# A change to a kernel

A Trainium2 kernel in raw Bass. Each change is traced through the code before it is run; then its result is given, and at the end why.

## The inputs

From the reference program:

~~~python
D_MODEL = 1024
BATCH = 1
SEQ = 512
DEPTH = 1
GLA_HEADS = 4
GLA_DK = 128
GLA_DV = 256
GLA_GATE_RANK = 16
GLA_GATE_NORM = 16.0
GLA_CHUNK = 64
SWA_HEADS = 16
SWA_KV_HEADS = 4
SWA_HEAD_DIM = 64
SWA_WINDOW = 128
SWA_BLOCK = 128
ROPE_THETA = 500000.0
ROPE_DIM = SWA_HEAD_DIM // 4
PEER_HEADS = 8
PEER_NKEYS = 128
PEER_EXPERTS = PEER_NKEYS * PEER_NKEYS
PEER_QDIM = 256
PEER_TOPK = 16
PEER_TOKEN_BLOCK = 128
NORM_EPS = 1e-6
GLA_KW = GLA_HEADS * GLA_DK
GLA_VW = GLA_HEADS * GLA_DV
SWA_QW = SWA_HEADS * SWA_HEAD_DIM
SWA_KVW = SWA_KV_HEADS * SWA_HEAD_DIM
IN_SPLITS = (GLA_KW, GLA_KW, GLA_VW, GLA_VW, GLA_GATE_RANK, SWA_QW, SWA_KVW, SWA_KVW, D_MODEL, D_MODEL)
IN_WIDTH = sum(IN_SPLITS)
IN_SPLIT_POINTS = tuple(int(v) for v in np.cumsum(IN_SPLITS)[:-1])
DEPTH_2 = 2
N_MIXERS = 2
GDN_K_HEADS = 8
GDN_V_HEADS = 16
GDN_HEAD_K = 128
GDN_HEAD_V = 128
GDN_CONV = 4
GDN_CHUNK = 64
GDN_QK = GDN_K_HEADS * GDN_HEAD_K
GDN_V = GDN_V_HEADS * GDN_HEAD_V
SC_CONV = 3
def setup_inputs(seed=0):
    out = dict(first_inputs(seed))
    for name, value in second_inputs(seed + 1).items():
        if name != "x":
            out[name + "_2"] = value
    return out
def setup_inputs(seed=0):
    import zlib
    import numpy as np
    out = dict(_drawn_inputs(seed))
    spreads = {}
    factors = {'gla_norm_g': 4.431,
     'q_norm_g': 8.0,
     'k_norm_g': 8.0,
     'attn_sinks': 8.0,
     'norm_ffn_g': 8.0}
    for name, (base, spread) in spreads.items():
        noise = np.random.default_rng([zlib.crc32(name.encode()), seed]).standard_normal(out[name].shape)
        drawn = base * np.exp(spread * noise) if base else spread * noise
        out[name] = __import__('jax').numpy.asarray(drawn.astype(out[name].dtype))
    for name, factor in factors.items():
        out[name] = (out[name] * factor).astype(out[name].dtype)
    return out
~~~

## The kernel

This version passes the check below. Parts that the changes do not touch are left out, as marked.

~~~python
from contextlib import ExitStack
import numpy as np
import concourse.bass as bass
from concourse import mybir
F32 = mybir.dt.float32
F32R = mybir.dt.float32r
U32 = mybir.dt.uint32
ALU = mybir.AluOpType
ACT = mybir.ActivationFunctionType
AX_X = mybir.AxisListType.X
P = 128
T = 512
NT = T // P
D = 1024
KD = D // P
EPS = 1e-6
C = 64
NCH = T // C
GLA_H, GLA_DK, GLA_DV, GLA_R = 4, 128, 256, 16
GLA_COLS = 2 * GLA_DK + 2 * GLA_DV
SWA_H, SWA_KV, HD = 16, 4, 64
GRP = SWA_H // SWA_KV
SWA_COLS = (GRP + 2) * HD
ROPE_HALF = 8
PEER_H, PEER_K, NKEYS = 8, 16, 128
# ... lines 26 to 30 left out
TOP = 224 * 1024 - 128
NEG = -1e30
def mm3(pe, out, lhs, rhs, start, stop):
    (lh, ll), (rh, rl) = lhs, rhs
    pe.matmul(out, lh, rh, start=start, stop=False)
    pe.matmul(out, lh, rl, start=False, stop=False)
    return pe.matmul(out, ll, rh, start=False, stop=stop)
# ... lines 38 to 45 left out
def flat(ap):
    return ap.rearrange("p a b -> p (a b)")
class Phase:
# ... lines 49 to 57 left out
    def sb(self, name, shape, dt=F32):
        return self.ctx.enter_context(self.nc.sbuf_tensor(f"{self.tag}_{name}", shape, dt))
    def psum(self, name="ps"):
        return self.ctx.enter_context(self.nc.psum_tensor(f"{self.tag}_{name}", [P, 8, 512], F32))
    def sem(self, name):
        self.sems.append(self.nc.alloc_semaphore(f"{self.tag}_{name}"))
        return self.sems[-1]
class Ahead:
    def __init__(self, nc, tag, below, shape, src):
        size = int(np.prod(shape[1:])) * 4
        at = TOP - below * 1024
        self.raw = nc.alloc_sbuf_tensor_at(f"{tag}_first_raw", shape, F32, offset=at + 2 * size)
        self.wh = nc.alloc_sbuf_tensor_at(f"{tag}_first_wh", shape, F32R, offset=at)
        self.wl = nc.alloc_sbuf_tensor_at(f"{tag}_first_wl", shape, F32R, offset=at + size)
        self.src = src
        self.raw_in, self.w_hi, self.w_lo = (nc.alloc_semaphore(f"{tag}_first_{n}") for n in ("raw_in", "w_hi", "w_lo"))
class GlaFirst:
    def __init__(self, nc, w_dram, glr_dram):
        self.raw = nc.alloc_sbuf_tensor_at("gla_raw", [P, KD, GLA_COLS], F32, offset=TOP - 24 * 1024)
# ... lines 77 to 80 left out
        self.raw_in, self.glr_in, self.zeroed = (nc.alloc_semaphore(f"gla_first_{n}") for n in ("raw_in", "glr_in", "zeroed"))
class GdnFirst:
    def __init__(self, nc):
# ... lines 84 to 90 stand in the diff
        xn = ph.sb("xn", [P, NT, D])
        gain = ph.sb("gain", [P, KD])
        ss = ph.sb("ss", [P, NT])
# ... lines 94 to 96 left out
        ps = ph.psum()
        gain_in, x_in, squared, mean_ok, root_ok, rstd_ok, scaled, turned, hi_ok, lo_ok = (
            ph.sem(n) for n in ("gain_in", "x_in", "squared", "mean_ok", "root_ok", "rstd_ok", "scaled",
                                "turned", "hi_ok", "lo_ok"))
        with nc.Block() as block:
            @block.sync
            def _(sp):
# ... lines 104 to 107 left out
                if first is not None:
                    sp.dma_start(first.glr[:], first.glr_dram).then_inc(first.glr_in, 16)
                    sp.dma_start(first.raw[:], first.w_dram).then_inc(first.raw_in, 16)
            if first is not None:
                @block.gpsimd
                def _(pool):
                    pool.memset(first.gh[:].bitcast(F32), 0.0).then_inc(first.zeroed, 1)
                    pool.memset(first.gl[:].bitcast(F32), 0.0).then_inc(first.zeroed, 1)
# ... lines 116 to 147 left out
def gla(nc, hh, hl, oa, ident, drams, first, nxt):
    w_dram, glr_dram, gk2_dram, bgk_dram, gain_dram, tri_dram, reset_dram = drams
    with Phase(nc, "gla") as ph:
        weights = [P, KD, GLA_COLS]
        wh = nc.alloc_sbuf_tensor_at("gla_wh", weights, F32R, offset=TOP - 72 * 1024)
        wl = nc.alloc_sbuf_tensor_at("gla_wl", weights, F32R, offset=TOP - 48 * 1024)
        raw, raw_in, gh, gl, glr, glr_in = first.raw, first.raw_in, first.gh, first.gl, first.glr, first.glr_in
# ... lines 155 to 162 left out
        reset = ph.sb("reset", [P, T])
# ... lines 164 to 185 left out
        ps = ph.psum()
        small_in, gain_in = ph.sem("small_in"), ph.sem("gain_in")
        zeroed = ph.sem("zeroed")
# ... lines 189 to 191 left out
        w_hi, w_lo = ph.sem("w_hi"), ph.sem("w_lo")
# ... lines 193 to 204 left out
        with nc.Block() as block:
# ... lines 206 to 234 left out
                def split(h):
                    act.wait_ge(raw_in, 16 * (h + 1))
                    act.activation(wh[:, :, QK], raw[:, :, QK], ACT.Copy).then_inc(w_hi, 1)
                    act.activation(wh[:, :, VR], raw[:, :, VR], ACT.Copy).then_inc(w_hi, 1)
# ... lines 239 to 284 left out
            def _(dve):
                def split(h, part):
                    cols = (QK, VR)[part]
                    dve.wait_ge(w_hi, 2 * h + part + 1)
                    dve.tensor_tensor(wl[:, :, cols], raw[:, :, cols], wh[:, :, cols].bitcast(F32), ALU.subtract).then_inc(w_lo, 1)
# ... lines 290 to 317 left out
                def step(h):
# ... lines 319 to 333 left out
                    for c in range(2):
                        rows = slice(c * C, (c + 1) * C)
# ... lines 336 to 367 left out
            def _(pe):
# ... lines 369 to 384 left out
                def step(h):
# ... lines 386 to 395 left out
                    for bank, col, sem in ((2, 2 * P, v_ok), (4, 2 * P + GLA_DV, r_ok)):
                        if bank == 4:
                            after(pe, og_ok, h * NT)
                        for n in range(NT):
                            for k in range(KD):
                                rows = slice(n * P, (n + 1) * P)
# ... lines 402 to 411 left out
                    for n in range(NT):
                        rows = slice(n * P, (n + 1) * P)
# ... lines 414 to 417 left out
                    for c in range(NS):
                        rows = slice((c % 2) * C, (c % 2 + 1) * C)
# ... lines 420 to 431 left out
def swa_heads(nc, hh, hl, qT, kT, v, ident, drams, first):
    w_dram, qg_dram, kg_dram, cos_dram, sin_dram = drams
    NH = GRP + 1
    with Phase(nc, "sh") as ph:
        raw = first.raw
        wh = [first.wh, ph.sb("wh1", [P, KD, SWA_COLS], F32R)]
        wl = [first.wl, ph.sb("wl1", [P, KD, SWA_COLS], F32R)]
        raw_in, w_hi, w_lo = first.raw_in, first.w_hi, first.w_lo
# ... lines 440 to 447 left out
        ps = ph.psum()
# ... lines 449 to 455 left out
        heads = range(SWA_KV)
        with nc.Block() as block:
# ... lines 458 to 471 left out
                def split(h):
                    act.wait_ge(raw_in, 16 * (h + 1))
                    if h >= 2:
                        act.wait_ge(proj, (h - 1) * NT)
                    act.activation(wh[h % 2][:], raw[:], ACT.Copy).then_inc(w_hi, 1)
# ... lines 477 to 531 left out
            def _(pe):
                def project(h):
                    pe.wait_ge(w_hi, h + 1)
                    pe.wait_ge(w_lo, h + 1)
                    for n in range(NT):
                        if h:
                            pe.wait_ge(pj_ok, (h - 1) * NT + n + 1)
                        rows = slice(n * P, (n + 1) * P)
# ... lines 540 to 553 left out
def swa_attend(nc, hh, hl, qT, kT, v, ob, ga, ident, drams, nxt):
# ... lines 555 to 558 left out
    with Phase(nc, "swa") as ph:
# ... lines 560 to 564 left out
        raw = [ph.sb(f"raw{u}", [P, KD, P]) for u in range(2)]
        wh = [ph.sb(f"wh{u}", [P, KD, P], F32R) for u in range(2)]
        wl = [ph.sb(f"wl{u}", [P, KD, P], F32R) for u in range(2)]
        ps = ph.psum()
# ... lines 569 to 575 left out
        with nc.Block() as block:
# ... lines 577 to 637 left out
            def _(dve):
# ... lines 639 to 667 left out
                for u in range(U):
# ... lines 669 to 679 left out
                    for odd in range(2):
                        rows = slice(odd * HD, (odd + 1) * HD)
# ... lines 682 to 687 left out
            def _(pe):
                def score(u):
# ... lines 690 to 693 left out
                    for s in range(GRP):
                        half = slice((s // 2) * HD, (s // 2 + 1) * HD)
# ... lines 696 to 709 left out
                ahead = gates()
# ... lines 711 to 733 left out
def merge(nc, hh, hl, oa, ob, mt, ga, w_dram, first, nxt):
    with Phase(nc, "mrg") as ph:
        raw = [first.raw, ph.sb("raw1", [P, 2, KD, P])]
        wh = [first.wh, ph.sb("wh1", [P, 2, KD, P], F32R)]
        wl = [first.wl, ph.sb("wl1", [P, 2, KD, P], F32R)]
# ... lines 739 to 741 left out
        ps = ph.psum()
        raw_in, w_hi, w_lo = [first.raw_in, ph.sem("raw_in")], [first.w_hi, ph.sem("w_hi")], [first.w_lo, ph.sem("w_lo")]
# ... lines 744 to 759 left out
                def split(j, u):
                    act.wait_ge(raw_in[u], 16 * (j + 1))
                    after(act, gemm[u], (u + 1) * j)
                    act.activation(wh[u][:], raw[u][:], ACT.Copy).then_inc(w_hi[u], 1)
# ... lines 764 to 780 left out
                def split(j, u):
                    dve.wait_ge(w_hi[u], j + 1)
                    dve.tensor_tensor(wl[u][:], raw[u][:], wh[u][:].bitcast(F32), ALU.subtract).then_inc(w_lo[u], 1)
# ... lines 784 to 813 left out
class Arena:
    def __init__(self, nc, ph, nbytes, name, start=None):
# ... lines 816 to 825 left out
    def sb(self, name, shape, dt=F32):
        at = self.here
        self.here += (int(np.prod(shape[1:])) * 4 + 31) // 32 * 32
        assert self.here <= self.end, name
        return self.nc.alloc_sbuf_tensor_at(f"{self.tag}_{name}", shape, dt, offset=at)
def project(nc, tag, src, kt, w_dram, res_dram, x, store, first, ident, hh, hl, post_dram=None, pre_dram=None, nxt=None, start=None):
    RAW, RING, LAST = 3, 5, TAIL
    post, pre = post_dram is not None, pre_dram is not None
    HALF = D // 2
    with Phase(nc, tag) as ph:
        area = Arena(nc, ph, 57 * 1024 + 512, "area", start)
        raw = [first.raw] + [area.sb(f"raw{i}", [P, D]) for i in range(1, RAW)]
        wh = [first.wh] + [area.sb(f"wh{i}", [P, D], F32R) for i in range(1, RING)]
        wl = [first.wl] + [area.sb(f"wl{i}", [P, D], F32R) for i in range(1, RING)]
# ... lines 840 to 842 left out
        ps = ph.psum()
        w_hi, w_lo = first.w_hi, first.w_lo
        raw_in = [first.raw_in] + [ph.sem(f"raw_in{i}") for i in range(1, RAW)]
# ... lines 846 to 849 left out
        def rows(n):
# ... lines 851 to 975 left out
def peer(nc, hh, hl, x, ident, drams, g_dram, h_dram, load, store, first_q):
# ... lines 977 to 980 left out
    UB, RING, Q, GT, PER = 2, 3, 4, 64, 16
# ... lines 982 to 987 left out
    EARLY, PARTS = (B_END - A_END) * EACH, 4
# ... lines 989 to 997 left out
    with Phase(nc, "pe") as ph:
        u_raw = [flat(x[:])[:, i * 2048:(i + 1) * 2048].rearrange("p (k c) -> p k c", k=KD) for i in range(2)]
        split = Arena(nc, ph, 48 * 1024, "split")
# ... lines 1001 to 1012 left out
        area = Arena(nc, ph, 80 * 1024 + 768, "arena")
        iota = area.sb("iota", [P, NKEYS])
        area.keep()
        raw, wh, wl = first_q.raw, first_q.wh, first_q.wl
        raw_in, w_hi, w_lo = first_q.raw_in, first_q.w_hi, first_q.w_lo
# ... lines 1018 to 1041 left out
        first = [area.sb(f"first{u}", [P, Q, NKEYS]) for u in range(4)]
# ... lines 1043 to 1053 left out
        ps = ph.psum()
# ... lines 1055 to 1081 left out
        with nc.Block() as block:
            @block.sync
            def _(sp):
# ... lines 1085 to 1095 left out
                def keep_g(n, part):
                    if part == 0:
                        sp.wait_ge(staged, (n + 1) * (GT // Q))
                    rows = slice(part * NKEYS // PARTS, (part + 1) * NKEYS // PARTS)
# ... lines 1100 to 1152 left out
            def _(act):
# ... lines 1154 to 1228 left out
                def body(j):
                    for r in range(BODY):
                        t, it = j * BODY + (A_END + r), j * BODY + r
                        split_u(t + AHEAD, t + AHEAD, 16 * ((t + AHEAD) // 2 + 1))
                        for e in range(UB):
                            gelu(t, t, e, 16 * (t // 2))
                            for q in range(2 * e, 2 * e + 2):
# ... lines 1236 to 1238 left out
                                at = (r % 4) * PER + q * Q
# ... lines 1240 to 1472 left out
            def _(pe):
# ... lines 1474 to 1540 left out
                def weighed(i):
                    for r in range(2):
# ... lines 1543 to 1549 left out
                        for o in range(2 * ND):
                            if begin and o == 4:
                                pe.wait_ge(gelu_ok, UB * NU)
                            n, cs = o // 2, slice((o % 2) * 512, (o % 2 + 1) * 512)
                            rows = slice(n * P, (n + 1) * P)
                            for e in range(UB):
                                last = mm3(pe, ps[:, (o + 4) % 8, :], (whi[r][:, e, rows], wlo[r][:, e, rows]),
                                           (vh[r][:, e, cs], vl[r][:, e, cs]), begin and e == 0, end and e == UB - 1)
                            if end:
                                last.then_inc(fin, 1)
# ... lines 1560 to 1568 stand in the diff
        weights, at0 = [P, KD, 2 * P], (TOP - 24 * 1024, TOP - 48 * 1024)
# ... lines 1570 to 1575 stand in the diff
        one = ph.sb("one", [P, 1])
        cs = [ph.sb(f"cs{u}", [P, 2, T]) for u in range(2)]
        kqp = [ph.sb(f"kqp{u}", [P, NCH, 4, C]) for u in range(2)]
        sqq = ph.sb("sqq", [P, NCH, 2, C])
        E = [ph.sb(f"e{u}", [P, NCH, C]) for u in range(2)]
# ... lines 1581 to 1589 stand in the diff
        ssk, ssq, rk2, rq2, rk, bcol, tcol = (ph.sb(n, [P, KH, NCH]) for n in ("ssk", "ssq", "rk2", "rq2", "rk", "bcol", "tcol"))
        rr = ph.sb("rr", [P, P])
        rt, bt, br = (ph.sb(n, [P, C]) for n in ("rt", "bt", "br"))
        ps = ph.psum()
        at = area[:, 0:C * C].rearrange("p (s t) -> p s t", s=C)
        utf = area[:, C * C:2 * C * C]
        ut = utf.rearrange("p (c i) -> p c i", c=C)
        tmp = area[:, 2 * C * C:2 * C * C + 1024]
        DIAG = H * C + H
        def halves(first):
# ... lines 1600 to 1602 left out
        LO, HI = slice(32, 48), slice(0, 16)
        grow, yrow, erow, egrow, ekrow, dlrow, reset = (area[LO, i * T:(i + 1) * T] for i in range(7))
# ... lines 1605 to 1609 left out
        def cell(bank, i):
            return ps[:, bank + i // 4, (i % 4) * P:(i % 4 + 1) * P]
        def wide(tile, i, first):
# ... lines 1613 to 1623 stand in the diff
            return w_dram[n % KH, n // KH]
        def packed(h, field):
            return pk_dram[h][:, :, field].rearrange("i p f -> p i f")
# ... lines 1627 to 1629 left out
        def low_done(eng, n):
            if n < OWN:
                eng.wait_ge(w_lo, n)
            else:
                eng.wait_ge(w_lov, n - OWN + 1)
# ... lines 1635 to 1641 left out
        with nc.Block() as block:
            @block.sync
            def _(sp):
                sp.dma_start(flat(raw[0][:])[:, 0:KD * P].rearrange("p (k c) -> p k c", k=KD), ba_dram).then_inc(ba_in, 16)
                sp.dma_start(small[LO, 0:1], alog_dram).then_inc(small_in, 16)
                sp.dma_start(small[LO, 1:2], dt_dram).then_inc(small_in, 16)
                sp.dma_start(reset, reset_dram[0:GDN_VH, :]).then_inc(small_in, 16)
# ... lines 1649 to 1651 left out
                sp.dma_start(conv[:], conv_dram).then_inc(conv_in, 16)
                sp.dma_start(mask[:], mask_dram).then_inc(conv_in, 16)
                sp.wait_ge(w_lo0, 1)
                sp.dma_start(raw[0][:], source(2)).then_inc(w_in[0], 16)
                sp.wait_ge(row_v, 6)
                sp.dma_start(rows_dram[0].rearrange("a h t -> (a h) t"), grow).then_inc(rows_out, 16)
                sp.wait_ge(row_a, 6)
                sp.dma_start(rows_dram[3].rearrange("a h t -> (a h) t"), egrow).then_inc(rows_out, 16)
                sp.dma_start(rows_dram[2].rearrange("a h t -> (a h) t"), ekrow).then_inc(rows_out, 16)
                sp.dma_start(sd_dram, sdrow[LO, :]).then_inc(rows_out, 16)
                sp.dma_start(rows_dram[1].rearrange("a h t -> (a h) t"), beta).then_inc(rows_out, 16)
                sp.wait_ge(rows_out, 16 * 5)
                for rw, a, to in [(rw, a, a) for rw in range(4) for a in range(2)] + [(3, 1, 0), (3, 0, 1)]:
                    slot = rw if to == a else 4
                    sp.dma_start(R[:, slot, :, to, :], rows_dram[rw, a].rearrange("h (i w) -> h i w", w=C)).then_inc(r_in, 16)
                for a in range(2):
                    sp.dma_start(flat(E[0][:])[a * C:(a + 1) * C, :], rows_dram[0, a, 0].partition_broadcast(C)).then_inc(g_in[0], 16)
                sp.dma_start(bt[:], rows_dram[1].rearrange("a h (i w) -> (a h i) w", w=C)).then_inc(bt_in, 16)
                def keep(h):
                    b = h % 2
                    sp.wait_ge(ke_ok, h + 1)
                    for a in range(2):
                        sp.dma_start(ad_dram[a, h].rearrange("i s t -> s i t"), ke[b][a * C:(a + 1) * C, :, :]).then_inc(ke_out[b], 16)
                    sp.wait_ge(qe_ok, h + 1)
                    sp.dma_start(packed(h, GDN_AT), qe[b][:]).then_inc(qe_out[b], 16)
                    sp.wait_ge(kd_ok, h + 1)
# ... lines 1678 to 1684 stand in the diff
                        sp.dma_start(raw[(it + 3) % 2][:], source(it + 3)).then_inc(w_in[(it + 3) % 2], 16)
                    if 1 <= it <= KH:
                        keep(it - 1)
                    if it < KH:
                        sp.wait_ge(silu_ok, 4 * it + 4)
                        sp.dma_start(packed(it, GDN_QK), kqp[it % 2][:].rearrange("p i f w -> p i (f w)")).then_inc(kqp_out[it % 2], 16)
                    if it + 1 < KH:
                        b = (it + 1) % 2
                        for a in range(2):
                            sp.dma_start(flat(E[b][:])[a * C:(a + 1) * C, :],
                                         rows_dram[0, a, it + 1].partition_broadcast(C)).then_inc(g_in[b], 16)
                    if it == KH:
# ... lines 1697 to 1700 left out
                            sp.wait_ge(kqp_out[b], 16 * (KH // 2))
                        sp.dma_start(at, ad_dram.rearrange("a h i s t -> (a h i) s t")).then_inc(at_in, 16)
# ... lines 1703 to 1729 stand in the diff
                for b in range(2):
                    pool.memset(qe[b][:], 0.0).then_inc(zeroed, 1)
                def low(n):
                    pool.wait_ge(w_hi, n + 1)
                    pool.tensor_tensor(wl[n % 2][:], raw[n % 2][:], wh[n % 2][:].bitcast(F32), ALU.subtract).then_inc(w_lo, 1)
# ... lines 1735 to 1742 left out
                pool.wait_ge(conv_in, 32)
                pool.wait_ge(cols_ok, 1)
                pool.memset(utf, 0.0).then_inc(zeroed, 1)
                pool.wait_ge(zeroed, 3)
                pool.memset(utf[:, 0:C * C:C + 1], 1.0).then_inc(zeroed, 1)
# ... lines 1748 to 1751 left out
                pool.wait_ge(elim, 2 * (H - 1))
                pool.memset(at[:, H:C, H:C], 0.0).then_inc(cleared, 1)
                pool.wait_ge(proj, NB - 1)
                for l in range(2):
                    pool.memset(first.ub[l][:], 0.0).then_inc(first.zeroed, 1)
                    pool.memset(first.rc[l][:], 0.0).then_inc(first.zeroed, 1)
# ... lines 1758 to 1964 left out
            def _(pe):
# ... lines 1966 to 1991 left out
                for it in range(NB):
                    ahead = project(it + 1) if it + 1 < NB else iter(())
# ... lines 1994 to 2009 left out
                    if it < KH:
# ... lines 2011 to 2029 left out
                        for i in range(NCH):
                            last = pe.transpose(cell(6, i), wide(kqp[b], i, 1), ident[:])
                        last.then_inc(ktr_ok, 1)
                    else:
                        m = it - KH
                        pe.wait_ge(silu_ok, 4 * KH + m + 1)
                        if m == 0:
                            pe.wait_ge(rr_ok, 1)
# ... lines 2038 to 2040 left out
                        if m >= 2:
                            pe.wait_ge(vb_ok, m - 1)
# ... lines 2043 to 2048 stand in the diff
    with Phase(nc, "gb") as ph:
        pk = [ph.sb(f"pk{u}", [P, GDN_AT.start]) for u in range(NR)]
        at = [[ph.sb(f"at{u}{l}", [P, B, P]) for l in range(2)] for u in range(2)]
        ub = [first.ub] + [[ph.sb(f"ub{u}{l}", [P, B, P]) for l in range(2)] for u in range(1, 3)]
        rc, rc_in, zeroed = first.rc, first.rc_in, first.zeroed
        m1 = ph.sb("m1", [P, B, P])
        shape = [P, KD, P]
        raw = [first_z.raw, ph.sb("raw1", shape)]
        wh = [first_z.wh, ph.sb("wh1", shape, F32R)]
        wl = [first_z.wl, ph.sb("wl1", shape, F32R)]
# ... lines 2059 to 2063 left out
        pt = ph.sb("pt", [P, 2, T])
        junk = ph.sb("junk", [P, B, P])
        gain = ph.sb("gain", [P, 1])
        sd = ph.sb("sd", [P, 2, KH, NCH])
        ss = ph.sb("ss", [P, 2, 2, NCH])
        ms, rt, rs = (ph.sb(n, [P, 2, NCH]) for n in ("ms", "rt", "rs"))
        ps = ph.psum()
        z_hi, z_lo, z_in = first_z.w_hi, first_z.w_lo, [first_z.raw_in, ph.sem("z_in")]
        z_mm, z_sb, m1_mm, m1_ok, m2_mm, merged = (ph.sem(n) for n in "z_mm z_sb m1_mm m1_ok m2_mm merged".split())
        (small_in, o_ok, og_ok, ms_ok, root_ok, rs_ok, scaled, turned, joined, hi_ok, lo_ok) = (
            ph.sem(n) for n in ("small_in o_ok og_ok ms_ok root_ok rs_ok scaled turned joined hi_ok "
                                "lo_ok").split())
        pk_in = [ph.sem(f"pk_in{u}") for u in range(NR)]
        at_in = [[ph.sem(f"at_in{u}{l}") for l in range(2)] for u in range(2)]
        ub_in = [first.ub_in] + [[ph.sem(f"ub_in{u}{l}") for l in range(2)] for u in range(1, 3)]
        x_ok, r_ok, t_ok, vn_ok, d_ok, s_ok, q_ok, sq_ok = (
# ... lines 2080 to 2086 stand in the diff
            return pk[(2 * g + l) % NR]
        def head(l, g):
            return 2 * (g // NCH) + l
# ... lines 2090 to 2104 left out
        with nc.Block() as block:
            @block.sync
            def _(sp):
# ... lines 2108 to 2116 left out
                def load_at(l, g):
# ... lines 2118 to 2120 left out
                    sp.dma_start(at[u][l][:], pk_dram[head(l, g), i:i + B][:, :, GDN_AT].rearrange("i p f -> p i f")).then_inc(at_in[u][l], 16)
                def load_u(l, g):
# ... lines 2123 to 2125 left out
                    else:
                        sp.wait_ge(zeroed, 2 * u + l + 3)
                    for a in range(2):
                        sp.dma_start(ub[u][l][rows[a], :, a * C:(a + 1) * C],
                                     ud_dram[a, h, i:i + B].rearrange("i c t -> c i t")).then_inc(ub_in[u][l], 16)
                def load_rc(n):
                    l, i, h = n % 2, n // 2 * B % NCH, head(n % 2, n // 2 * B)
                    sp.wait_ge(m2_mm, n - 1)
                    for a in range(2):
                        sp.dma_start(rc[l][rows[a], :, a * C:(a + 1) * C],
                                     rc_dram[a, h, i:i + B].rearrange("i c t -> c i t")).then_inc(rc_in[l], 16)
# ... lines 2137 to 2143 left out
                sp.dma_start(sd[:].rearrange("p a h i -> p (a h i)"),
                             sd_dram.rearrange("v i -> (v i)").partition_broadcast(P)).then_inc(small_in, 16)
                sp.dma_start(gain[:], gain_dram).then_inc(small_in, 16)
                for g in (1, 2):
                    for l in range(2):
# ... lines 2149 to 2154 stand in the diff
                    load_at(l, B)
                load_z(2)
# ... lines 2157 to 2172 left out
                sp.dma_start(nxt.raw[:], nxt.src).then_inc(nxt.raw_in, 16)
# ... lines 2174 to 2180 left out
                def split(f):
                    pool.wait_ge(z_in[f % 2], 16 * (f // 2) + 16)
                    if f >= 2:
                        pool.wait_ge(z_mm, f - 1)
                    pool.tensor_copy(wh[f % 2][:], raw[f % 2][:]).then_inc(z_hi, 1)
                    pool.wait_ge(z_hi, f + 1)
                    pool.tensor_tensor(wl[f % 2][:], raw[f % 2][:], wh[f % 2][:].bitcast(F32), ALU.subtract).then_inc(z_lo, 1)
# ... lines 2188 to 2206 left out
            def _(act):
# ... lines 2208 to 2238 left out
                def gate(f):
# ... lines 2240 to 2242 left out
                    act.activation(gz[(f // 4) % 2][f // 2 % 2][:, f % 2, :], ps[:, BZ + f % 2, :], ACT.Silu).then_inc(z_sb, 1)
                def corner(n):
# ... lines 2245 to 2247 left out
                    else:
                        act.wait_ge(zeroed, 9)
                    for a in range(2):
                        part, cut = slice(a * C + H, a * C + C), slice(a * C, a * C + H)
                        last = act.activation(m1[part, :, cut], by_block(ps[:, BT, :])[part, :, cut], ACT.Copy, scale=-1.0)
# ... lines 2253 to 2255 left out
                for g in range(LAST):
# ... lines 2257 to 2267 left out
                    if g % B == B - 1:
                        square(0, g)
# ... lines 2270 to 2275 stand in the diff
                finish(0, STEPS - 1)
                finish(1, STEPS - 1)
            @block.vector
            def _(dve):
                def rest(l, g):
# ... lines 2281 to 2284 left out
                    for a in range(2):
                        last = dve.scalar_tensor_tensor(r[l][rows[a], :], bx(l, a)[rows[a], :], gcols[rows[a], 0, h, i:i + 1],
                                                        slot(l, g)[rows[a], GDN_VB], ALU.mult, ALU.add)
# ... lines 2288 to 2382 left out
                for l in range(2):
                    for half in range(2):
                        join(l, STEPS - 1, half)
            @block.tensor
            def _(pe):
                def project():
                    for f in range(2 * KH):
                        pe.wait_ge(z_hi, f + 1)
# ... lines 2391 to 2397 stand in the diff
                                last.then_inc(z_mm, 1)
                            yield
                ahead = project()
                def corner(n, joins):
                    pe.wait_ge(rc_in[n % 2], 32 * (n // 2) + 32)
# ... lines 2403 to 2406 left out
                    for j in range(B):
                        last = pe.matmul(ps[:, BT, j * P:(j + 1) * P], rc[n % 2][:, j, :], rc[n % 2][:, j, :], start=True, stop=True)
                    last.then_inc(m1_mm, 1)
                def merge(n):
                    pe.wait_ge(m1_ok, n + 1)
                    for j in range(B):
                        last = pe.matmul(ps[:, BT, j * P:(j + 1) * P], m1[:, j, :], rc[n % 2][:, j, :], start=True, stop=True)
# ... lines 2414 to 2443 left out
                def within(l, g):
                    u = (g // B) % 2
                    pe.wait_ge(at_in[u][l], 16 * (g // (2 * B)) + 16)
                    if burst(l, g):
                        pe.wait_ge(og_ok, burst(l, g))
                    for j in range(B):
                        last = pe.matmul(ps[:, BO, j * P:(j + 1) * P], at[u][l][:, j, :], vn[l][:, j, :], start=True, stop=True)
                    last.then_inc(o_ok, 1)
                def turn(l, c, half):
                    pe.wait_ge(scaled, 2 * c + l + 1)
                    pe.wait_ge(merged, min(4 * (c + 1) + 5 + l, NM))
                    if 4 * c + 2 * l + half:
                        pe.wait_ge(joined, 4 * c + 2 * l + half)
                    for j in range(B):
                        last = pe.transpose(ps[:, BT, j * P:(j + 1) * P], og[c % 2][l][:, half * B + j, :], ident[:])
                    last.then_inc(turned, 1)
                for n in range(2):
                    corner(n, 0)
                    next(ahead)
                    next(ahead)
                    merge(n)
                for g in range(LAST):
                    c, i = g // NCH, g % NCH
                    n = due(c, i)
# ... lines 2468 to 2478 stand in the diff
                        turn(0, c - 1, i - 3)
                    if c and i in (6, 7):
                        turn(1, c - 1, i - 6)
# ... lines 2482 to 2493 stand in the diff
                    for half in range(2):
                        turn(l, STEPS - 1, half)
def short_conv(nc, hh, hl, ot, drams, first, nxt):
    w_dram, conv_dram = drams
    N = SC_TILES
    with Phase(nc, "sc") as ph:
        raw = [first.raw, ph.sb("raw1", [P, KD, 2 * P])]
        wh = [first.wh, ph.sb("wh1", [P, KD, 2 * P], F32R)]
        wl = [first.wl, ph.sb("wl1", [P, KD, 2 * P], F32R)]
# ... lines 2503 to 2509 left out
        ps = ph.psum()
        conv_in, zeroed, cg_ok, cu_ok, tap, sz_ok, y_ok, yz_ok, hi_ok, lo_ok = (
            ph.sem(n) for n in ("conv_in", "zeroed", "cg_ok", "cu_ok", "tap", "sz_ok", "y_ok", "yz_ok", "hi_ok", "lo_ok"))
        raw_in, w_hi, w_lo = [first.raw_in, ph.sem("raw_in")], [first.w_hi, ph.sem("w_hi")], [first.w_lo, ph.sem("w_lo")]
        gemm = [ph.sem(f"gemm{i}") for i in range(2)]
        with nc.Block() as block:
# ... lines 2516 to 2531 left out
                def split(j, i):
                    act.wait_ge(raw_in[i], 16 * (j + 1))
                    after(act, gemm[i], 2 * j)
                    act.activation(wh[i][:], raw[i][:], ACT.Copy).then_inc(w_hi[i], 1)
# ... lines 2536 to 2554 left out
            def _(dve):
                def split(j, i):
                    dve.wait_ge(w_hi[i], j + 1)
                    dve.tensor_tensor(wl[i][:], raw[i][:], wh[i][:].bitcast(F32), ALU.subtract).then_inc(w_lo[i], 1)
                def step(j):
# ... lines 2560 to 2580 left out
                    dve.tensor_tensor(ot[1][:, j, :], yz[:], ot[0][:, j, :].bitcast(F32), ALU.subtract).then_inc(lo_ok, 1)
                dve.memset(cu[:, 0:2], 0.0).then_inc(zeroed, 1)
                dve.wait_ge(zeroed, 1)
                dve.wait_ge(conv_in, 16)
# ... lines 2585 to 2587 left out
            def _(pe):
                def step(j):
                    for i in range(2):
# ... lines 2591 to 2593 left out
                        for half in range(2):
                            for k in range(KD):
                                cols = slice(half * P, (half + 1) * P)
                                last = mm3(pe, ps[:, 2 * i + half, :], (wh[i][:, k, cols], wl[i][:, k, cols]),
# ... lines 2598 to 2600 left out
def second_block(nc, sb, ident, hh, hl, a, x2_dram, gdn_drams, out):
    rows_dram, sd_dram, ad_dram, ud_dram, rc_dram, pk_dram = gdn_drams
    gb_first = GdnFirst(nc)
    z_first = Ahead(nc, "z", 12, [P, KD, P], a["gdn_w"][0, 2][:, :, 0:P])
    go_first = Ahead(nc, "go", 12, [P, D], a["gdn_wo"][0])
    sc_first = Ahead(nc, "sc", 36, [P, KD, 2 * P], a["sc_w"][0, 0])
    so_first = Ahead(nc, "so", 12, [P, D], a["sc_wo"][0])
# ... lines 2608 to 2614 stand in the diff
        project(nc, "go", ot, 2 * KD, a["gdn_wo"], x2_dram, xo, None, go_first, ident, hh, hl,
                a["post_gain0"], a["pre_gain1"], sc_first)
        short_conv(nc, hh, hl, ot, (a["sc_w"], a["sc_conv"]), sc_first, so_first)
        project(nc, "so", ot, 2 * KD, a["sc_wo"], None, xo, out, so_first, ident, hh, hl, a["post_gain1"])
def program(nc, a, out):
    x1_dram = nc.dram_tensor("x1_scratch", (T, D), F32, kind="Internal").ap()
    x2_dram = nc.dram_tensor("x2_scratch", (T, D), F32, kind="Internal").ap()
    gdn_drams = [nc.dram_tensor(f"{n}_scratch", shape, F32, kind="Internal").ap()
                 for n, shape in (("rows", (4, 2, GDN_KH, T)), ("sd", (GDN_VH, NCH)), ("ad", (2, GDN_KH, NCH, C, C)),
                                  ("ud", (2, GDN_KH, NCH, C, C)), ("rc", (2, GDN_KH, NCH, C, C)),
                                  ("pk", (GDN_KH, NCH, P, GDN_F)))]
    g_dram = nc.dram_tensor("gate_scratch", (PEER_DENSE * P // 64, NKEYS, NKEYS, 64), F32, kind="Internal").ap()
    h_dram = nc.dram_tensor("hidden_scratch", (NKEYS // 2, P, 2 * PEER_DENSE * P), F32, kind="Internal").ap()
    with ExitStack() as top:
        def sb(name, shape, dt=F32, ctx=top):
            return ctx.enter_context(nc.sbuf_tensor(name, shape, dt))
        ident = sb("ident", [P, P])
        hh = sb("hh", [P, KD, T], F32R)
        hl = sb("hl", [P, KD, T], F32R)
        ident_in = nc.alloc_semaphore("ident_in")
        with nc.Block() as block:
            @block.sync
            def _(sp):
                sp.dma_start(ident[:], a["ident"]).then_inc(ident_in, 16)
# ... lines 2639 to 2676 left out
def laid_out(i):
# ... lines 2678 to 2690 left out
    a["reset"] = np.tile((ar(T) % C != 0).astype(np.float32), (P, 1))
# ... lines 2692 to 2751 left out
~~~

## The check

Each version is built for the chip and then run in the instruction-level simulator with its race detector on. The run must end, and the outputs must be finite and agree with the reference within bounds. A version can fail by a data race, a semaphore race, a deadlock, NaN or inf, wrong values, a read of memory that it has not written, or a refusal by the build. The simulator fills memory that was never written with NaN and refuses most reads of bytes that still belong to an earlier tile. The race detector takes semaphore waits and drains, with what follows from them, as order. Queue order serves between TensorE's matmuls and transposes, except in the row-tile case below; on another engine it does not order a compute instruction's write after an earlier compute instruction's read, whatever the distance. It also counts as data races, when nothing orders them, two engines on one PSUM bank and 32-partition quadrant, reads included; two matmuls from different row tiles of one tiling mode into one bank and quadrant; and two Pool instructions in which different Q7 cores both read or both write the same 16 partitions, the cores being counted from each operand's start partition. A wait on an engine's compute instruction covers its earlier compute instructions. Most reads of SBUF or PSUM bytes last written under another tensor's name are refused, padding included.

## Change 1, to the kernel above

~~~diff
--- before.py
+++ after.py
@@ -84,7 +84,7 @@
         shape = [P, 4, P]
         self.rc = [nc.alloc_sbuf_tensor_at(f"gb_rc{l}", shape, F32, offset=TOP - (20 - 2 * l) * 1024) for l in range(2)]
         self.ub = [nc.alloc_sbuf_tensor_at(f"gb_ub0{l}", shape, F32, offset=TOP - (16 - 2 * l) * 1024) for l in range(2)]
-        self.zeroed = nc.alloc_semaphore("gb_first_zeroed")
+        self.zeroed, self.kept, self.rest_out = (nc.alloc_semaphore(f"gb_first_{n}") for n in ("zeroed", "kept", "rest_out"))
         self.rc_in, self.ub_in = ([nc.alloc_semaphore(f"gb_first_{n}{l}") for l in range(2)] for n in ("rc_in", "ub_in"))
 def norm_transposed(nc, tag, x, gain_dram, ident, hh, hl, load_from=None, first=None):
     with Phase(nc, tag) as ph:
@@ -1560,9 +1560,9 @@
                         if not end:
                             last.then_inc(outp, 1)
                 pair_loop(pe, weighed)
-GDN_F = 640
+GDN_F, GDN_BZ, GDN_Z0 = 640, 5, 4
 GDN_QK, GDN_KD, GDN_VB, GDN_AT = (slice(a, b) for a, b in ((0, 256), (256, 384), (384, 512), (512, 640)))
-def gdn_front(nc, hh, hl, ident, gcols, rows_dram, sd_dram, ad_dram, ud_dram, rc_dram, pk_dram, drams, first, first_z):
+def gdn_front(nc, hh, hl, ident, gcols, rows_dram, sd_dram, ad_dram, ud_dram, rc_dram, pk_dram, drams, first, first_z, ot_end):
     w_dram, ba_dram, conv_dram, alog_dram, dt_dram, reset_dram, mask_dram = drams
     KH, NB, H = GDN_KH, 2 * GDN_KH, C // 2
     with Phase(nc, "gf") as ph:
@@ -1570,6 +1570,9 @@
         wh = [nc.alloc_sbuf_tensor_at(f"gf_wh{u}", weights, F32R, offset=at0[u]) for u in range(2)]
         wl = [nc.alloc_sbuf_tensor_at(f"gf_wl{u}", weights, F32R, offset=at0[u] + 8 * 1024) for u in range(2)]
         raw = [nc.alloc_sbuf_tensor_at(f"gf_raw{u}", weights, F32, offset=at0[u] + 16 * 1024) for u in range(2)]
+        area = ph.sb("area", [P, 2 * C * C + 1536])
+        vb = [ph.sb(f"vb{u}", [P, NCH, P]) for u in range(2)]
+        assert nc.sbuf_base <= ot_end
         bah, bal = (ph.sb(n, [P, KD, P], F32R) for n in ("bah", "bal"))
         conv = ph.sb("conv", [P, KH, 4, 4])
         mask = ph.sb("mask", [P, C])
@@ -1581,9 +1584,7 @@
         ke = [ph.sb(f"ke{u}", [P, NCH, C]) for u in range(2)]
         qe = [ph.sb(f"qe{u}", [P, NCH, P]) for u in range(2)]
         kd = [ph.sb(f"kd{u}", [P, NCH, P]) for u in range(2)]
-        vb = [ph.sb(f"vb{u}", [P, NCH, P]) for u in range(2)]
         junk = ph.sb("junk", [P, NCH, P])
-        area = ph.sb("area", [P, 2 * C * C + 1536])
         small = ph.sb("small", [P, 4])
         sdrow = ph.sb("sdrow", [P, NCH])
         cols = ph.sb("cols", [P, 5, KH, NCH])
@@ -1613,11 +1614,11 @@
             return tile[:, i, first:first + 2, :].rearrange("p f w -> p (f w)")
         (small_in, ba_in, ba_hi, ba_lo, logits, row_v, row_a, rows_out, r_in, turned, cols_ok, w_hi, w_lo, proj, tap0, tap,
          silu_ok, sq_ok, ss_mm, ssq_ok, kk_ok, ktr_ok, dif, dd_ok, e_ok, ke_ok, qe_ok, kd_ok, ssk_ok, vtr_ok, vb_ok, zeroed,
-         ones_ok, at_in, bt_in, rt_in, rho_v, rho_a, rho_mm, rr_ok, scaled, elim, u_out, row_v2, conv_in, w_lo0, w_lov, turned_u, kept_u, cleared) = (
+         ones_ok, at_in, bt_in, rt_in, rho_v, rho_a, rho_mm, rr_ok, scaled, elim, u_out, rc_out, row_v2, conv_in, w_lo0, w_lov, turned_u, kept_u, cleared) = (
             ph.sem(n) for n in ("small_in ba_in ba_hi ba_lo logits row_v row_a rows_out r_in turned cols_ok w_hi w_lo proj tap0 "
                                 "tap silu_ok sq_ok ss_mm ssq_ok kk_ok ktr_ok dif dd_ok e_ok ke_ok qe_ok kd_ok ssk_ok vtr_ok "
                                 "vb_ok zeroed ones_ok at_in bt_in rt_in rho_v rho_a rho_mm rr_ok scaled elim "
-                                "u_out row_v2 conv_in w_lo0 w_lov turned_u kept_u cleared").split())
+                                "u_out rc_out row_v2 conv_in w_lo0 w_lov turned_u kept_u cleared").split())
         w_in, g_in, kqp_out, ke_out, qe_out, kd_out, vb_out = (
             [ph.sem(f"{n}{u}") for u in range(2)] for n in "w_in g_in kqp_out ke_out qe_out kd_out vb_out".split())
         def source(n):
@@ -1678,7 +1679,15 @@
                     sp.dma_start(packed(h, GDN_KD), kd[b][:]).then_inc(kd_out[b], 16)
                 def keep_v(m):
                     sp.wait_ge(vb_ok, m + 1)
-                    sp.dma_start(packed(m, GDN_VB), vb[m % 2][:]).then_inc(vb_out[m % 2], 16)
+                    sp.dma_start(packed(m, GDN_VB), vb[m % 2][:]).then_inc(vb_out[m % 2] if m < KH - 2 else first.kept, 16)
+                def store_blocks(dram, tile, a, heads, signal):
+                    rows = slice((a * KH + heads.start) * NCH, (a * KH + heads.stop) * NCH)
+                    sp.dma_start(dram[a, heads].rearrange("h i c t -> (h i) (c t)"), tile[rows, :]).then_inc(signal, 16)
+                def load_first(dram, tiles, signals):
+                    for l in range(2):
+                        for a in range(2):
+                            half = slice(a * C, (a + 1) * C)
+                            sp.dma_start(tiles[l][half, :, half], dram[a, l, 0:4].rearrange("i c t -> c i t")).then_inc(signals[l], 16)
                 for it in range(NB):
                     if it + 3 < NB:
                         low_done(sp, it + 1)
@@ -1703,27 +1712,30 @@
                         sp.wait_ge(rr_ok, 1)
                         for a in range(2):
                             sp.dma_start(rt[a * C:(a + 1) * C, :], rr[0:C, a * C:(a + 1) * C]).then_inc(rt_in, 16)
-                    if it > KH:
-                        keep_v(it - KH - 1)
                     if it == KH + 6:
+                        low_done(sp, NB - 2)
+                        sp.dma_start(first_z.raw[:], first_z.src).then_inc(first_z.raw_in, 16)
                         sp.wait_ge(elim, 2 * (H - 1))
-                        sp.dma_start(ud_dram.rearrange("a h i c t -> (a h i) (c t)"), utf).then_inc(u_out, 16)
                         sp.wait_ge(turned_u, 1)
                         sp.wait_ge(kept_u, 1)
                         sp.wait_ge(cleared, 1)
-                        sp.dma_start(rc_dram.rearrange("a h i c t -> (a h i) (c t)"), flat(at)).then_inc(u_out, 16)
-                low_done(sp, NB - 2)
-                sp.dma_start(first_z.raw[:], first_z.src).then_inc(first_z.raw_in, 16)
+                        for a in range(2):
+                            store_blocks(rc_dram, flat(at), a, slice(0, 2), rc_out)
+                        for a in range(2):
+                            store_blocks(ud_dram, utf, a, slice(0, 2), u_out)
+                    if it > KH:
+                        keep_v(it - KH - 1)
+                sp.wait_ge(first.zeroed, 4)
+                sp.wait_ge(rc_out, 32)
+                load_first(rc_dram, first.rc, first.rc_in)
                 sp.wait_ge(u_out, 32)
-                sp.wait_ge(first.zeroed, 4)
-                for l in range(2):
-                    for a in range(2):
-                        half = slice(a * C, (a + 1) * C)
-                        sp.dma_start(first.rc[l][half, :, half], rc_dram[a, l, 0:4].rearrange("i c t -> c i t")).then_inc(first.rc_in[l], 16)
-                        sp.dma_start(first.ub[l][half, :, half], ud_dram[a, l, 0:4].rearrange("i c t -> c i t")).then_inc(first.ub_in[l], 16)
+                load_first(ud_dram, first.ub, first.ub_in)
                 keep_v(KH - 1)
+                for a in range(2):
+                    store_blocks(rc_dram, flat(at), a, slice(2, KH), first.rest_out)
+                    store_blocks(ud_dram, utf, a, slice(2, KH), first.rest_out)
                 for b in range(2):
-                    sp.wait_ge(vb_out[b], 16 * (KH // 2))
+                    sp.wait_ge(vb_out[b], 16 * (KH // 2 - 1))
             @block.gpsimd
             def _(pool):
                 pool.memset(one[:], 1.0).then_inc(ones_ok, 1)
@@ -2043,6 +2055,11 @@
                         for i in range(NCH):
                             last = pe.transpose(cell(4 + 2 * (m % 2), i), wide(kqp[it % 2], i, 0), ident[:])
                         last.then_inc(vtr_ok, 1)
+                pe.wait_ge(first_z.w_hi, 1)
+                pe.wait_ge(first_z.w_lo, 1)
+                pe.wait_ge(vb_ok, KH - 1)
+                for k in range(GDN_Z0):
+                    mm3(pe, ps[:, GDN_BZ, :], (first_z.wh[:, k, :], first_z.wl[:, k, :]), (hh[:, k, :], hl[:, k, :]), k == 0, False)
 def gdn_back(nc, hh, hl, ot, ident, gcols, sd_dram, ud_dram, rc_dram, pk_dram, drams, first, first_z, nxt):
     w_dram, gain_dram = drams
     KH, NR, STEPS, B, H = GDN_KH, 6, GDN_KH // 2, 4, C // 2
@@ -2080,7 +2097,7 @@
             [ph.sem(f"{n}{l}") for l in range(2)] for n in "x_ok r_ok t_ok vn_ok d_ok s_ok q_ok sq_ok".split())
         NS, LAST = NCH - 1, STEPS * NCH
         full = [P, NCH, P]
-        BO, BZ, BT = 4, 5, 7
+        BO, BZ, BT = 4, GDN_BZ, 7
         NM = 4 * STEPS
         rows = (slice(0, C), slice(C, P))
         def slot(l, g):
@@ -2149,6 +2166,8 @@
                         load(l, g)
                 for l in range(2):
                     load_at(l, 0)
+                sp.wait_ge(first.rest_out, 16 * 4)
+                sp.wait_ge(first.kept, 32)
                 for l in range(2):
                     load_u(l, B)
                     load_rc(2 + l)
@@ -2270,6 +2289,9 @@
                     if c and i == 1:
                         root(c - 1)
                     if c and i in (5, 7):
+                        if c == 1 and i == 5:
+                            act.wait_ge(first.rest_out, 16 * 4)
+                            act.wait_ge(first.kept, 32)
                         finish(i // 7, c - 1)
                 square(1, LAST - 1)
                 root(STEPS - 1)
@@ -2391,7 +2413,7 @@
                         pe.wait_ge(z_lo, f + 1)
                         if f >= 2:
                             pe.wait_ge(z_sb, f - 1)
-                        for k in range(KD):
+                        for k in range(GDN_Z0 if f == 0 else 0, KD):
                             last = mm3(pe, ps[:, BZ + f % 2, :], (wh[f % 2][:, k, :], wl[f % 2][:, k, :]), (hh[:, k, :], hl[:, k, :]),
                                        k == 0, k == KD - 1)
                             if k == KD - 1:
@@ -2468,11 +2490,12 @@
                     if n is not None:
                         corner(n, 4 * max(c - 1, 0) + (2 if c and i == 5 else 0))
                     carry(0, g)
-                    next(ahead, None)
                     if g:
+                        next(ahead, None)
                         spread(1, g - 1)
                     solve(0, g)
-                    next(ahead, None)
+                    if g:
+                        next(ahead, None)
                     if n is not None:
                         merge(n)
                     if c and i in (3, 4):
@@ -2482,12 +2505,14 @@
                     if g and g % B == 0:
                         within(1, g - 1)
                     carry(1, g)
-                    next(ahead, None)
+                    if g:
+                        next(ahead, None)
                     spread(0, g)
                     solve(1, g)
                     if g % B == B - 1:
                         within(0, g)
-                    next(ahead, None)
+                    if g:
+                        next(ahead, None)
                 spread(1, LAST - 1)
                 within(1, LAST - 1)
                 for l in range(2):
@@ -2608,7 +2633,8 @@
     with ExitStack() as o:
         gcols = sb("gcols", [P, 4, GDN_KH, NCH], F32, o)
         gdn_front(nc, hh, hl, ident, gcols, rows_dram, sd_dram, ad_dram, ud_dram, rc_dram, pk_dram,
-                  [a[n] for n in ("gdn_w", "gdn_ba", "gdn_conv", "a_log", "dt_bias", "reset", "gdn_mask")], gb_first, z_first)
+                  [a[n] for n in ("gdn_w", "gdn_ba", "gdn_conv", "a_log", "dt_bias", "reset", "gdn_mask")], gb_first, z_first,
+                  nc.sbuf_base + 4 * KD * T * 4)
         ot = (sb("oth", [P, 2 * KD, T], F32R, o), sb("otl", [P, 2 * KD, T], F32R, o))
         gdn_back(nc, hh, hl, ot, ident, gcols, sd_dram, ud_dram, rc_dram, pk_dram, (a["gdn_w"], a["gdn_gain"]), gb_first, z_first, go_first)
         xo = sb("x3", [P, NT, D], F32, o)
~~~

### Trace

1. The hunks in order.
- GdnFirst gains semaphores `kept` and `rest_out`.
- `GDN_BZ, GDN_Z0 = 5, 4` are added, and `gdn_front` takes `ot_end`.
- `area` and `vb` move to the front of the gf allocations, with an assert on `nc.sbuf_base`.
- A new semaphore `rc_out` is added.
- `keep_v` signals `first.kept` for m of 6 and 7. `store_blocks` and `load_first` are new helpers.
- At it == 14 the z prefetch moves up, the stores are split by heads, and `keep_v` moves after them. The remaining stores go at the end on `rest_out`, and the `vb_out` wait falls to 48.
- The gf TensorE tail adds 12 matmuls into bank 5.
- gb sets `BZ = GDN_BZ`. SP waits on `rest_out` and `kept`, and so does ACT before its first `finish`.
- gb project f = 0 starts at k = 4, and the four `next(ahead)` calls of g = 0 are dropped.
- The caller passes `nc.sbuf_base + 4 * KD * T * 4`.

2. Does the SBUF still being read by late DMAs stay intact? `area` is 2·4096+1536 = 9728 words, or 38912 bytes. `vb` is 2·8·128·4 = 8192 bytes. Together they are 47104 bytes from the base after gcols. `ot` is two tiles of 16·512·4 = 32768 bytes, so 65536, and `4 * KD * T * 4` is 65536 as well. `oth` and `otl` are the first allocations after gf, so both late-read tiles lie under `ot`, and gb's own tiles start beyond. The total size of gf is unchanged, since tiles only move.

3. Who writes `ot` first in gb? PE runs `turn(0, 0, ·)` at c = 1, i = 3 and 4, and ACT runs `finish(0, 0)` at i = 5. So scaling and turning come before `finish`, and the join buffer `pt` is a gb tile. The body of `finish` is left out. `hi_ok` and `lo_ok` suggest that ACT writes the high half there and that the low half follows it. The added waits `act.wait_ge(first.rest_out, 16 * 4)` and `act.wait_ge(first.kept, 32)` stand before the first `finish`. The low-half writer would then be ordered through `hi_ok`.

4. Semaphore counts.
- `rest_out` takes two tensors times a in 0..1, four DMAs, so 64, and the waits ask 64.
- `kept` takes m = 6 and 7, so 32, and the waits ask 32.
- `vb_out[0]` takes m = 0, 2, 4 and `vb_out[1]` takes 1, 3, 5. That is 48 each, equal to 16·(8//2−1).
- `rc_out` and `u_out` each take two DMAs, 32 each.
- `rc_in[l]` and `ub_in[l]` get 32 per l, which on `rc_in` is what `corner(0)` and `corner(1)` ask with `32 * (n // 2) + 32`.

The waits on `rest_out`, `kept`, `rc_out` and `u_out`, and SP's last ones on `vb_out`, ask for the full sum, so no partial DMA count can satisfy them, in line with the Trainium skill's DMA page on completion increments.

5. Indices of `store_blocks`. Rows are (a·8+start)·8: heads 0..1 give partitions 0–15 and 64–79, and heads 2..7 give 16–63 and 80–127. These are disjoint and cover 128. The DRAM side `dram[a, heads]` gives the same (h i) order of rows and 4096 columns. `load_first` reads heads 0 and 1, blocks 0..3, which are inside the first part and come after `rc_out` or `u_out` reaches 32.

6. DRAM reads in gb. Before the new waits, SP loads pk slots for early g, heads 0 and 1, whose `vb` parts were waited on through `vb_out`. `load_u(l, B)` and `load_rc(2 + l)` come after the waits. Heads 6 and 7 of pk, carried by `kept`, are needed at g from 24, also later on the SP queue. This closes.

7. z prefetch at it = 14. `first_z.raw` is at TOP−4K..TOP, inside `raw[0]` (TOP−8K..TOP). The last even weight block is n = 14, fetched at it = 11. `low_done(sp, NB - 2)` waits for the low part of block 14, which itself follows its high part. So both readers of `raw[0]` are done. Block 15 goes to `raw[1]`.

8. Can SP now deadlock at it = 14? It waits for `elim` 62, `turned_u`, `kept_u` and `cleared` before `keep_v(5)`. A vb(7) write needs `vb_out[1]` at 48, hence `keep_v(5)`. If the elimination or the turning stood behind vb(7) on its queue, this would cycle. Those queues (lines 1758 to 1964 and 1966 to 2043) are partly left out. The placement at it == KH+6 indicates that elimination ends around m = 6, whose vb needs only `keep_v(4)`, issued at it = 13. This stays open, with no printed cycle.

9. The TensorE tail in gf. `vtr` at m uses banks 4+2·(m%2) and the next one: m = 6 takes banks 4 and 5, m = 7 takes 6 and 7. `pe.wait_ge(vb_ok, KH - 1)` is 7, so the vb of m = 6 has been read out of bank 5. Bank 5 is free of the visible readers. Any U transposes' banks are left out.

10. Who raises `first_z.w_hi` and `w_lo` inside gf? The diff adds no splitter. Ahead holds `wh`, `wl`, `w_hi` and `w_lo` so that the preceding phase can split ahead, and `first_z` was already a gf argument. The gf split is in left-out lines. The gb Pool `split(f)` is general in f, and its calls are left out as well. If gf had no split, this wait would hang, and that remains a residual risk.

11. Does the accumulation survive the phase change? gf issues k = 0..3 with start only at k = 0. gb continues with k = 4..7 and `k == 0` false. The Trainium skill's PSUM page says that only TensorE instructions change the written bits, and that a matmul without `first_mm` adds where the bit is set. The gb prologue's `corner` and `merge` use bank 7, so nothing printed clears bank 5 in between. A matmul writes through start and adds in PSUM, so data and bits carry over.

12. Is it a refused read, since `gf_ps` wrote the bytes and `gb_ps` adds to them? The check speaks of reads of bytes last written under another name. The ACT gate reads bank 5 after `z_mm`, when every byte was last written under `gb_ps`. Whether the add itself counts as a read is not settled by the printed text.

13. The f = 0 schedule. Before, k = 0..3 ran in the prologue (four `next` calls) and k = 4..7 at g = 0. Now the prologue runs k = 4..7 and g = 0 runs none, so f = 1 begins at g = 1 in both. Yields: 124 now, against 4+31·4 = 128 calls. The last k still raises `z_mm` once per f. Pool's `split(2)` overwrites `wh[0]` after `z_mm` reaches 1, and PE order puts the gf matmuls before that.

14. gf phase end: SP no longer waits for four stores and two vb stores. Their semaphores live in GdnFirst, outside the phase's list, so a clear of phase semaphores would not touch them. The existing prefetches cross the boundary in the same way.

15. Weighing. The riskiest new access is the gb matmul adding onto bank 5 written under the gf name, closed by the written-bit rule and by the corners using bank 7. Next is the late DMA read of `area` under `ot`, closed by ACT's waits on 64 and 32. The remaining doubts are the split producer in gf and the order around `keep_v(5)`, both in left-out lines and neither contradicted. The forecast is a pass.

Verdict before the run: it passes the check (chance of passing: 73 in 100).

### Result

The version read memory that it had not written, or went out of bounds.

~~~text
RuntimeError: Attempt to read data for psum tensor gb_ps (id: 10) accessed memory that's potentially conflicting with
  - gf_ps (line 61, 
~~~

## Trying a fix

Step 12 left this open: `gb_ps` (id: 10) is accessed, `gf_ps` (line 61) conflicts; the message is cut there. The matmuls from `GDN_Z0` add to bank 5 without a start under the new name. One PSUM tensor must span both phases and end before `go` allocates its own.

~~~diff
--- before.py
+++ after.py
@@ -1563,5 +1563,5 @@
 GDN_F, GDN_BZ, GDN_Z0 = 640, 5, 4
 GDN_QK, GDN_KD, GDN_VB, GDN_AT = (slice(a, b) for a, b in ((0, 256), (256, 384), (384, 512), (512, 640)))
-def gdn_front(nc, hh, hl, ident, gcols, rows_dram, sd_dram, ad_dram, ud_dram, rc_dram, pk_dram, drams, first, first_z, ot_end):
+def gdn_front(nc, hh, hl, ident, gcols, rows_dram, sd_dram, ad_dram, ud_dram, rc_dram, pk_dram, drams, first, first_z, ot_end, ps):
     w_dram, ba_dram, conv_dram, alog_dram, dt_dram, reset_dram, mask_dram = drams
     KH, NB, H = GDN_KH, 2 * GDN_KH, C // 2
@@ -1592,5 +1592,4 @@
         rr = ph.sb("rr", [P, P])
         rt, bt, br = (ph.sb(n, [P, C]) for n in ("rt", "bt", "br"))
-        ps = ph.psum()
         at = area[:, 0:C * C].rearrange("p (s t) -> p s t", s=C)
         utf = area[:, C * C:2 * C * C]
@@ -2061,5 +2060,5 @@
                 for k in range(GDN_Z0):
                     mm3(pe, ps[:, GDN_BZ, :], (first_z.wh[:, k, :], first_z.wl[:, k, :]), (hh[:, k, :], hl[:, k, :]), k == 0, False)
-def gdn_back(nc, hh, hl, ot, ident, gcols, sd_dram, ud_dram, rc_dram, pk_dram, drams, first, first_z, nxt):
+def gdn_back(nc, hh, hl, ot, ident, gcols, sd_dram, ud_dram, rc_dram, pk_dram, drams, first, first_z, nxt, ps):
     w_dram, gain_dram = drams
     KH, NR, STEPS, B, H = GDN_KH, 6, GDN_KH // 2, 4, C // 2
@@ -2085,5 +2084,4 @@
         ss = ph.sb("ss", [P, 2, 2, NCH])
         ms, rt, rs = (ph.sb(n, [P, 2, NCH]) for n in ("ms", "rt", "rs"))
-        ps = ph.psum()
         z_hi, z_lo, z_in = first_z.w_hi, first_z.w_lo, [first_z.raw_in, ph.sem("z_in")]
         z_mm, z_sb, m1_mm, m1_ok, m2_mm, merged = (ph.sem(n) for n in "z_mm z_sb m1_mm m1_ok m2_mm merged".split())
@@ -2633,9 +2631,10 @@
     with ExitStack() as o:
         gcols = sb("gcols", [P, 4, GDN_KH, NCH], F32, o)
-        gdn_front(nc, hh, hl, ident, gcols, rows_dram, sd_dram, ad_dram, ud_dram, rc_dram, pk_dram,
-                  [a[n] for n in ("gdn_w", "gdn_ba", "gdn_conv", "a_log", "dt_bias", "reset", "gdn_mask")], gb_first, z_first,
-                  nc.sbuf_base + 4 * KD * T * 4)
-        ot = (sb("oth", [P, 2 * KD, T], F32R, o), sb("otl", [P, 2 * KD, T], F32R, o))
-        gdn_back(nc, hh, hl, ot, ident, gcols, sd_dram, ud_dram, rc_dram, pk_dram, (a["gdn_w"], a["gdn_gain"]), gb_first, z_first, go_first)
+        with nc.psum_tensor("gdn_ps", [P, 8, 512], F32) as ps:
+            gdn_front(nc, hh, hl, ident, gcols, rows_dram, sd_dram, ad_dram, ud_dram, rc_dram, pk_dram,
+                      [a[n] for n in ("gdn_w", "gdn_ba", "gdn_conv", "a_log", "dt_bias", "reset", "gdn_mask")], gb_first, z_first,
+                      nc.sbuf_base + 4 * KD * T * 4, ps)
+            ot = (sb("oth", [P, 2 * KD, T], F32R, o), sb("otl", [P, 2 * KD, T], F32R, o))
+            gdn_back(nc, hh, hl, ot, ident, gcols, sd_dram, ud_dram, rc_dram, pk_dram, (a["gdn_w"], a["gdn_gain"]), gb_first, z_first, go_first, ps)
         xo = sb("x3", [P, NT, D], F32, o)
         project(nc, "go", ot, 2 * KD, a["gdn_wo"], x2_dram, xo, None, go_first, ident, hh, hl,
~~~

Both halves of the f = 0 accumulation now name `gdn_ps`, so the add meets bytes of its own tensor. It takes the same eight banks and is released before the `go` phase allocates PSUM; SBUF sizes are unchanged. The remaining risk is a fault in later gb code that the refusal hid, such as a race of the late `area` and `vb` stores with the first `ot` write. A pass is the likelier outcome. Chance of passing: 85 in 100.

The patched version passed the check.

The run confirms that this version passes, not run on a chip, with the f = 0 sum carried over bank 5 under one name. The patch only quiets the check: engines, waits, banks and arithmetic stay as they were. It gives up no overlap and no part of the change. The feared race of the late `area` and `vb` stores with `ot` was not reported, though no run tested those hunks alone.

## Why change 1 failed

The rule comes from the check: "Most reads of SBUF or PSUM bytes last written under another tensor's name are refused, padding included." A matmul that adds to a sum counts as such a read. Before the change block f = 0 was summed wholly in gb, and its first matmul, with `k == 0` true, overwrote bank 5 under gb's own name, so no sum crossed the two `ph.psum()` calls.

A chip should not be harmed by this fault. The Trainium skill's PSUM page says the written bits belong to physical PSUM, that only TensorE changes them, and that they persist. The printed prologue matmuls with `start=True` use bank 7, which leaves the bits of bank 5 alone. Not run on a chip.

The trace in hindsight. Step 12 found the place and dropped it: "Whether the add itself counts as a read is not settled by the printed text." Just before that it had cleared the ACT gate, which reads bank 5 only after `z_mm`, whereas the add with `k == 0` false comes earlier and needs the old sum. The check's sentence on another tensor's name, the two `ph.psum()` calls with different tags, and the PSUM page's wording that such a matmul accumulates onto the destination element together pointed to a refusal. The message, together with a patched version that changes only the tensor's name and lifetime, now shows that the add counts as a read.

Step 11 was right about the hardware, but answered whether the sum survives, not whether the checker accepts the name. Step 15 then called the access closed on that ground alone.

The counts in steps 2, 4, 5 and 13 hold on recount: 47104 against 65536 bytes, 64 and 32, partitions 0–15 and 64–79, 124 yields against 128 calls. The lines behind the doubts about the z split and `keep_v(5)` are unchanged in the patched version, which passed, so neither was a fault.

To carry over. When an accumulation group is split over two phases that each allocate PSUM under their own tag, check that the first continuing matmul, which reads the old sum, uses the same tensor as the matmul that started the group; surviving bits and data do not satisfy a checker that goes by name.
